# Earlier RMS norm for the next pass, moved norm buffers, interleaved final tiles, and merged HGRN difference instructions

A Trainium2 kernel in raw Bass, reviewed for correctness before it was run.

## The reference

~~~python
import math
import jax
import jax.numpy as jnp
from jax import lax
import numpy as np
D_MODEL = 1024
BATCH = 1
SEQ = 1024
DEPTH = 2
DEC_BATCH = 8
DEC_SEQ = 4
PAST_LEN = 8192
PAGE_SIZE = 128
MIX_W = D_MODEL
N_MIXERS = 4
BRANCH_W = MIX_W // N_MIXERS
S5_CH = 16
S5_GROUPS = BRANCH_W // S5_CH
S5_STATE = 64
HGRN_HEADS = 4
HGRN_DK = 64
HGRN_DV = BRANCH_W // HGRN_HEADS
MLSTM_HEADS = 4
MLSTM_DH = BRANCH_W // MLSTM_HEADS
RET_HEADS = 4
RET_DK = 32
RET_DV = BRANCH_W // RET_HEADS
ROPE_BASE = 10000.0
CHUNK = 64
EPS = 1e-6
LOGI_PAD = -1e30
PROJ_SIZES = (
    BRANCH_W, BRANCH_W,
    HGRN_HEADS * HGRN_DK, HGRN_HEADS * HGRN_DK, BRANCH_W, BRANCH_W,
    BRANCH_W, BRANCH_W, BRANCH_W, BRANCH_W, MLSTM_HEADS, MLSTM_HEADS, BRANCH_W,
    RET_HEADS * RET_DK, RET_HEADS * RET_DK, BRANCH_W, BRANCH_W,
)
D_IN = sum(PROJ_SIZES)
kernel_name = 'hymba_style_s5_hgrn2_mlstm_retnet_step'
def rmsnorm(x, w):
    xf = x.astype(jnp.float32)
    xf = xf * lax.rsqrt(jnp.mean(xf * xf, axis=-1, keepdims=True) + EPS)
    return (xf * w.astype(jnp.float32)).astype(x.dtype)
def head_norm(o):
    mu = jnp.mean(o, axis=-1, keepdims=True)
    var = jnp.mean(jnp.square(o - mu), axis=-1, keepdims=True)
    return (o - mu) * lax.rsqrt(var + EPS)
def to_heads(t, n_heads):
    b, l, _ = t.shape
    return t.reshape(b, l, n_heads, -1).transpose(0, 2, 1, 3)
def from_heads(t):
    b, h, l, d = t.shape
    return t.transpose(0, 2, 1, 3).reshape(b, l, h * d)
def pad_time(t, pad, value=0.0):
    widths = [(0, 0)] * t.ndim
    widths[2] = (0, pad)
    return jnp.pad(t, widths, constant_values=value)
def to_blocks(t, n_blk, c):
    b, h = t.shape[:2]
    return jnp.moveaxis(t.reshape((b, h, n_blk, c) + t.shape[3:]), 2, 0)
def rotary(t, pos):
    half = t.shape[-1] // 2
    inv_freq = ROPE_BASE ** (-jnp.arange(half, dtype=jnp.float32) / half)
    ang = pos.astype(jnp.float32)[:, None] * inv_freq[None, :]
    cos, sin = jnp.cos(ang), jnp.sin(ang)
    t1, t2 = t[..., :half], t[..., half:]
    return jnp.concatenate([t1 * cos - t2 * sin, t1 * sin + t2 * cos], axis=-1)
def chunked_gated_recurrence(q, k, v, log_f, s0):
    b_, h_, l_, _ = q.shape
    c = min(CHUNK, l_)
    n_blk = -(-l_ // c)
    pad = n_blk * c - l_
    if pad:
        q, k, v, log_f = (pad_time(t, pad) for t in (q, k, v, log_f))
    scalar_decay = log_f.shape[-1] == 1
    idx = jnp.arange(c)
    causal = idx[:, None] >= idx[None, :]
    def step(s, inp):
        qc, kc, vc, gc = inp
        cum = jnp.cumsum(gc, axis=2)
        inter = jnp.einsum('bhtk,bhkv->bhtv', qc * jnp.exp(cum), s)
        rel = cum[:, :, :, None, :] - cum[:, :, None, :, :]
        decay = jnp.exp(jnp.where(causal[:, :, None], rel, -jnp.inf))
        if scalar_decay:
            scores = jnp.einsum('bhtk,bhsk->bhts', qc, kc) * decay[..., 0]
        else:
            scores = jnp.einsum('bhtk,bhtsk,bhsk->bhts', qc, decay, kc)
        o = inter + jnp.einsum('bhts,bhsv->bhtv', scores, vc)
        last = cum[:, :, -1:, :]
        s = jnp.exp(last[:, :, 0, :])[..., None] * s + jnp.einsum('bhsk,bhsv->bhkv', kc * jnp.exp(last - cum), vc)
        return s, o
    s_fin, o = lax.scan(step, s0, tuple(to_blocks(t, n_blk, c) for t in (q, k, v, log_f)))
    o = jnp.moveaxis(o, 0, 2).reshape(b_, h_, n_blk * c, -1)[:, :, :l_]
    return o, s_fin
def mlstm_chunked(q, k, v, log_i, log_f, c0, n0, m0):
    b_, h_, l_, _ = q.shape
    c = min(CHUNK, l_)
    n_blk = -(-l_ // c)
    pad = n_blk * c - l_
    if pad:
        q, k, v, log_f = (pad_time(t, pad) for t in (q, k, v, log_f))
        log_i = pad_time(log_i, pad, LOGI_PAD)
    idx = jnp.arange(c)
    causal = idx[:, None] >= idx[None, :]
    def step(carry, inp):
        cs, ns, ms = carry
        qc, kc, vc, ic, fc = inp
        cum = jnp.cumsum(fc, axis=-1)
        w_prev = cum + ms[..., None]
        log_d = jnp.where(causal, cum[..., :, None] - cum[..., None, :] + ic[..., None, :], -jnp.inf)
        m_t = jnp.maximum(w_prev, jnp.max(log_d, axis=-1))
        d_mat = jnp.exp(log_d - m_t[..., None])
        s_prev = jnp.exp(w_prev - m_t)
        scores = jnp.einsum('bhtk,bhsk->bhts', qc, kc) * d_mat
        num = s_prev[..., None] * jnp.einsum('bhtk,bhkv->bhtv', qc, cs) + jnp.einsum('bhts,bhsv->bhtv', scores, vc)
        den = s_prev * jnp.einsum('bhtk,bhk->bht', qc, ns) + jnp.sum(scores, axis=-1)
        h = num / jnp.maximum(jnp.abs(den), jnp.exp(-m_t))[..., None]
        m_new = m_t[..., -1]
        w_k = jnp.exp(cum[..., -1:] - cum + ic - m_new[..., None])
        carry_scale = jnp.exp(cum[..., -1] + ms - m_new)
        cs = carry_scale[..., None, None] * cs + jnp.einsum('bhs,bhsk,bhsv->bhkv', w_k, kc, vc)
        ns = carry_scale[..., None] * ns + jnp.einsum('bhs,bhsk->bhk', w_k, kc)
        return (cs, ns, m_new), h
    (c_fin, n_fin, m_fin), h = lax.scan(
        step, (c0, n0, m0), tuple(to_blocks(t, n_blk, c) for t in (q, k, v, log_i, log_f)))
    h = jnp.moveaxis(h, 0, 2).reshape(b_, h_, n_blk * c, -1)[:, :, :l_]
    return h, c_fin, n_fin, m_fin
def s5_mixer(u, h0_re, h0_im, lam_re, lam_im, b_re, b_im, c_re, c_im, d_skip, log_dt, w_glu):
    bsz, l_, _ = u.shape
    f32 = jnp.float32
    lam = lax.complex(lam_re.astype(f32), lam_im.astype(f32))
    dt = jnp.exp(log_dt.astype(f32))[:, None]
    a_bar = jnp.exp(lam * dt)
    b_bar = ((a_bar - 1.0) / lam)[:, :, None] * lax.complex(b_re.astype(f32), b_im.astype(f32))
    c_mat = lax.complex(c_re.astype(f32), c_im.astype(f32))
    ug = u.reshape(bsz, l_, S5_GROUPS, S5_CH).astype(jnp.complex64)
    bu = jnp.einsum('gpc,blgc->blgp', b_bar, ug)
    bu = bu.at[:, 0].add(a_bar * lax.complex(h0_re.astype(f32), h0_im.astype(f32)))
    a_all = jnp.broadcast_to(a_bar, bu.shape)
    def combine(e1, e2):
        a1, x1 = e1
        a2, x2 = e2
        return a2 * a1, a2 * x1 + x2
    _, h = lax.associative_scan(combine, (a_all, bu), axis=1)
    y = jnp.real(jnp.einsum('gcp,blgp->blgc', c_mat, h)).reshape(bsz, l_, BRANCH_W) + d_skip.astype(f32) * u
    y = jax.nn.gelu(y)
    y = y * jax.nn.sigmoid(y @ w_glu.astype(f32))
    return y, jnp.real(h[:, -1]), jnp.imag(h[:, -1])
def trunk(x, pos, states, params):
    s5_re, s5_im, hg_s, ml_c, ml_n, ml_m, rt_s = states
    (norm_w, w_in, w_out, final_norm_w, lam_re, lam_im, b_re, b_im, c_re, c_im,
     s5_d, s5_log_dt, s5_w_glu, hgrn_lb_logits, mlstm_b_i, mlstm_b_f) = params
    f32 = jnp.float32
    split_points = [int(v) for v in np.cumsum(PROJ_SIZES)[:-1]]
    lower_bounds = jnp.cumsum(jax.nn.softmax(hgrn_lb_logits.astype(f32), axis=0), axis=0)
    lower_bounds = lower_bounds - lower_bounds[0]
    ret_log_decay = jnp.log(1.0 - 2.0 ** (-5.0 - jnp.arange(RET_HEADS, dtype=f32)))
    new = [[] for _ in range(7)]
    for l in range(DEPTH):
        h = rmsnorm(x, norm_w[l])
        proj = jnp.einsum('bld,de->ble', h, w_in[l]).astype(f32)
        (s5_x, s5_g, hg_q, hg_f, hg_i, hg_g, ml_q, ml_k, ml_v, ml_o, ml_i, ml_f, ml_g,
         rt_q, rt_k, rt_v, rt_g) = jnp.split(proj, split_points, axis=-1)
        s5_out, s5_hre, s5_him = s5_mixer(s5_x, s5_re[l], s5_im[l], lam_re[l], lam_im[l], b_re[l], b_im[l],
                                          c_re[l], c_im[l], s5_d[l], s5_log_dt[l], s5_w_glu[l])
        lb = lower_bounds[l].reshape(HGRN_HEADS, 1, HGRN_DK)
        hq = jax.nn.silu(to_heads(hg_q, HGRN_HEADS))
        log_f = jnp.logaddexp(jnp.log(lb), jnp.log1p(-lb) + jax.nn.log_sigmoid(to_heads(hg_f, HGRN_HEADS)))
        hk = -jnp.expm1(log_f)
        ho, hg_new = chunked_gated_recurrence(hq, hk, to_heads(hg_i, HGRN_HEADS), log_f, hg_s[l].astype(f32))
        hg_out = from_heads(head_norm(ho))
        mq = to_heads(ml_q, MLSTM_HEADS)
        mk = to_heads(ml_k, MLSTM_HEADS) * (MLSTM_DH ** -0.5)
        mv = to_heads(ml_v, MLSTM_HEADS)
        log_ig = (ml_i + mlstm_b_i[l].astype(f32)).transpose(0, 2, 1)
        log_fg = jax.nn.log_sigmoid(ml_f + mlstm_b_f[l].astype(f32)).transpose(0, 2, 1)
        mh, mc_new, mn_new, mm_new = mlstm_chunked(mq, mk, mv, log_ig, log_fg, ml_c[l].astype(f32),
                                                   ml_n[l].astype(f32), ml_m[l].astype(f32))
        ml_out = from_heads(head_norm(jax.nn.sigmoid(to_heads(ml_o, MLSTM_HEADS)) * mh))
        rq = rotary(to_heads(rt_q, RET_HEADS), pos)
        rk = rotary(to_heads(rt_k, RET_HEADS), pos) * (RET_DK ** -0.5)
        rv = to_heads(rt_v, RET_HEADS)
        log_g = jnp.broadcast_to(ret_log_decay[None, :, None, None], rq.shape[:3] + (1,))
        ro, rt_new = chunked_gated_recurrence(rq, rk, rv, log_g, rt_s[l].astype(f32))
        rt_out = from_heads(head_norm(ro))
        mixed = jnp.concatenate([s5_out * jax.nn.silu(s5_g), hg_out * jax.nn.silu(hg_g),
                                 ml_out * jax.nn.silu(ml_g), rt_out * jax.nn.silu(rt_g)], axis=-1)
        x = x + jnp.einsum('ble,ed->bld', mixed.astype(x.dtype), w_out[l])
        for lst, val in zip(new, (s5_hre, s5_him, hg_new, mc_new, mn_new, mm_new, rt_new)):
            lst.append(val)
    y = rmsnorm(x, final_norm_w)
    return y, [jnp.stack(v, axis=0) for v in new]
def setup_inputs(seed: int = 0) -> dict:
    key = jax.random.key(seed)
    ks = jax.random.split(key, 24)
    f32 = jnp.float32
    def nrm(k, shape, s):
        return jax.random.normal(k, shape, f32) * s
    return {
        'x_prompt': nrm(ks[0], (BATCH, SEQ, D_MODEL), 1.0),
        'x_sample': nrm(ks[1], (DEC_BATCH, DEC_SEQ, D_MODEL), 1.0),
        'state_s5_re': nrm(ks[2], (DEPTH, DEC_BATCH, S5_GROUPS, S5_STATE), 0.5),
        'state_s5_im': nrm(ks[3], (DEPTH, DEC_BATCH, S5_GROUPS, S5_STATE), 0.5),
        'state_hgrn': nrm(ks[4], (DEPTH, DEC_BATCH, HGRN_HEADS, HGRN_DK, HGRN_DV), 0.5),
        'state_mlstm_C': nrm(ks[5], (DEPTH, DEC_BATCH, MLSTM_HEADS, MLSTM_DH, MLSTM_DH), 0.5),
        'state_mlstm_n': nrm(ks[6], (DEPTH, DEC_BATCH, MLSTM_HEADS, MLSTM_DH), 0.5),
        'state_mlstm_m': nrm(ks[7], (DEPTH, DEC_BATCH, MLSTM_HEADS), 1.0),
        'state_ret': nrm(ks[8], (DEPTH, DEC_BATCH, RET_HEADS, RET_DK, RET_DV), 0.5),
        'norm_w': 1.0 + nrm(ks[9], (DEPTH, D_MODEL), 0.02),
        'w_in': nrm(ks[10], (DEPTH, D_MODEL, D_IN), D_MODEL ** -0.5),
        'w_out': nrm(ks[11], (DEPTH, MIX_W, D_MODEL), 0.5 * MIX_W ** -0.5),
        'final_norm_w': 1.0 + nrm(ks[12], (D_MODEL,), 0.02),
        's5_lambda_re': -0.5 + nrm(ks[13], (DEPTH, S5_GROUPS, S5_STATE), 0.01),
        's5_lambda_im': math.pi * jnp.arange(S5_STATE, dtype=f32) + nrm(ks[14], (DEPTH, S5_GROUPS, S5_STATE), 0.01),
        's5_B_re': nrm(ks[15], (DEPTH, S5_GROUPS, S5_STATE, S5_CH), (2 * S5_CH) ** -0.5),
        's5_B_im': nrm(ks[16], (DEPTH, S5_GROUPS, S5_STATE, S5_CH), (2 * S5_CH) ** -0.5),
        's5_C_re': nrm(ks[17], (DEPTH, S5_GROUPS, S5_CH, S5_STATE), (2 * S5_STATE) ** -0.5),
        's5_C_im': nrm(ks[18], (DEPTH, S5_GROUPS, S5_CH, S5_STATE), (2 * S5_STATE) ** -0.5),
        's5_D': nrm(ks[19], (DEPTH, BRANCH_W), 1.0),
        's5_log_dt': jax.random.uniform(ks[20], (DEPTH, S5_GROUPS), f32, math.log(1e-3), math.log(1e-1)),
        's5_w_glu': nrm(ks[21], (DEPTH, BRANCH_W, BRANCH_W), BRANCH_W ** -0.5),
        'hgrn_lb_logits': nrm(ks[22], (DEPTH, HGRN_HEADS * HGRN_DK), 1.0),
        'mlstm_b_i': nrm(ks[23], (DEPTH, MLSTM_HEADS), 0.1),
        'mlstm_b_f': jnp.linspace(3.0, 6.0, MLSTM_HEADS, dtype=f32)[None, :] + nrm(jax.random.fold_in(ks[23], 1), (DEPTH, MLSTM_HEADS), 0.1),
    }
def reference(x_prompt, x_sample, state_s5_re, state_s5_im, state_hgrn, state_mlstm_C, state_mlstm_n,
              state_mlstm_m, state_ret, norm_w, w_in, w_out, final_norm_w, s5_lambda_re, s5_lambda_im,
              s5_B_re, s5_B_im, s5_C_re, s5_C_im, s5_D, s5_log_dt, s5_w_glu, hgrn_lb_logits,
              mlstm_b_i, mlstm_b_f):
    f32 = jnp.float32
    params = (norm_w, w_in, w_out, final_norm_w, s5_lambda_re, s5_lambda_im, s5_B_re, s5_B_im,
              s5_C_re, s5_C_im, s5_D, s5_log_dt, s5_w_glu, hgrn_lb_logits, mlstm_b_i, mlstm_b_f)
    bp, lp = x_prompt.shape[0], x_prompt.shape[1]
    zero_states = (
        jnp.zeros((DEPTH, bp, S5_GROUPS, S5_STATE), f32),
        jnp.zeros((DEPTH, bp, S5_GROUPS, S5_STATE), f32),
        jnp.zeros((DEPTH, bp, HGRN_HEADS, HGRN_DK, HGRN_DV), f32),
        jnp.zeros((DEPTH, bp, MLSTM_HEADS, MLSTM_DH, MLSTM_DH), f32),
        jnp.zeros((DEPTH, bp, MLSTM_HEADS, MLSTM_DH), f32),
        jnp.zeros((DEPTH, bp, MLSTM_HEADS), f32),
        jnp.zeros((DEPTH, bp, RET_HEADS, RET_DK, RET_DV), f32),
    )
    pos_prompt = jnp.arange(lp, dtype=jnp.int32)
    pos_sample = PAST_LEN + jnp.arange(x_sample.shape[1], dtype=jnp.int32)
    y_prompt, (p_s5_re, p_s5_im, p_hgrn, p_mlstm_C, p_mlstm_n, p_mlstm_m, p_ret) = trunk(
        x_prompt, pos_prompt, zero_states, params)
    sample_states = (state_s5_re, state_s5_im, state_hgrn, state_mlstm_C, state_mlstm_n, state_mlstm_m, state_ret)
    y_sample, (d_s5_re, d_s5_im, d_hgrn, d_mlstm_C, d_mlstm_n, d_mlstm_m, d_ret) = trunk(
        x_sample, pos_sample, sample_states, params)
    return (y_prompt, y_sample,
            p_s5_re, p_s5_im, p_hgrn, p_mlstm_C, p_mlstm_n, p_mlstm_m, p_ret,
            d_s5_re, d_s5_im, d_hgrn, d_mlstm_C, d_mlstm_n, d_mlstm_m, d_ret)
_drawn_inputs = setup_inputs
def setup_inputs(seed=0):
    import zlib
    import numpy as np
    out = dict(_drawn_inputs(seed))
    spreads = {}
    factors = {}
    for name, (base, spread) in spreads.items():
        noise = np.random.default_rng([zlib.crc32(name.encode()), seed]).standard_normal(out[name].shape)
        drawn = base * np.exp(spread * noise) if base else spread * noise
        out[name] = jnp.asarray(drawn.astype(out[name].dtype))
    for name, factor in factors.items():
        out[name] = (out[name] * factor).astype(out[name].dtype)
    return out
~~~

## The kernel before

This version passed the check below.

Parts that the change does not touch are left out, as marked.

~~~python
from contextlib import ExitStack
import numpy as np
import concourse.bass as bass
from concourse import mybir
F32 = mybir.dt.float32
F32R = mybir.dt.float32r
U8 = mybir.dt.uint8
ALU = mybir.AluOpType
ACT = mybir.ActivationFunctionType
AX = mybir.AxisListType.X
P = 128
D = 1024
KT = D // P
SEQ, DEPTH, NB, DSEQ = 1024, 2, 8, 4
PAST = 8192
HALF = SEQ // 2
TS = NB * DSEQ
W = HALF + TS
WP = HALF + P
CH = 128
NCH = HALF // CH
WC = 264
D_IN = 3592
EPS = 1e-6
BLOCKS = [
# ... lines 26 to 33 left out
BLOCK = {b[0]: b for b in BLOCKS}
class Signal:
    def __init__(self, nc, ctx, name, keys, unit=1):
        self.sem = ctx.enter_context(nc.semaphore(name))
# ... lines 38 to 45 left out
class Chain:
    def __init__(self, nc, ctx, name):
        self.sem, self.n = ctx.enter_context(nc.semaphore(name)), 0
# ... lines 49 to 62 left out
def pieces_of_block(n, name):
# ... lines 64 to 66 left out
    return [(n, name) + k for k in kinds]
def weave(a, b):
    def groups(steps):
        out = []
# ... lines 71 to 86 left out
def make_plan(parts):
    passes = range(2 * DEPTH)
    def project(n, br, after=None):
        out, late = [], []
        for b in BLOCKS:
# ... lines 92 to 97 left out
        return out + late
    def mix(n, br):
        if br not in parts:
            return []
# ... lines 102 to 115 left out
        return out + [((br, n, cs[-1]), "D")]
    def norm(n):
        return [(("norm", n), t) for t in range(NCH + n % 2)]
    def outs(n):
        return [(("out", n), (n, b, t)) for b in range(4) for t in range(NCH + n % 2)]
    def s5set(l):
        return [(("s5set", l), x) for x in ("c", "v", "w", "s")] if "s5" in parts else []
    def s5(n, stages):
        return [(("s5", n), x) for x in stages] if "s5" in parts else []
    plan = norm(0) + weave(project(0, "hg", {"hg_f": [(("hgpre", 0), None)]}), s5set(0)[:2]) + s5set(0)[2:]
    head = mix(0, "hg")
    for n in passes:
        plan += weave(head, project(n, "ml", {"ml_ifg": [(("mlpre", n), None)]}))
        plan += [(("mlpre", n), "store")] if "ml" in parts else []
        plan += weave(mix(n, "ml"), project(n, "rt"))
        half = project(n, "s5", {"s5_x": s5(n, "u")})
        if n + 1 in passes:
            plan += weave(mix(n, "rt"), half + s5(n, "w"))
            plan += weave(s5(n, "ysgz"), norm(n + 1) + project(n + 1, "hg", {"hg_f": [(("hgpre", n + 1), None)]}))
            head = mix(n + 1, "hg")
            k = head.index((("hg", n + 1, 0), "D")) if head else 0
            sets = s5set(1) if n == 0 else []
            plan += weave(outs(n), head[:2] + sets[:1] + head[2:k] + sets[1:])
            head = head[k:]
        else:
            last = [(("final",), t) for t in range(2 * NCH + 1)]
            plan += weave(mix(n, "rt"), half + s5(n, "wys")) + s5(n, "gz") + weave(outs(n), last[:NCH]) + last[NCH:]
    return plan
LEVELS = [64, 32, 16, 8, 4, 2, 1]
NL = len(LEVELS)
SLEV = [2, 1]
CONST = {}
def constants():
    p = np.arange(P)[:, None]
    t = np.arange(P)[None, :]
    same = (np.arange(TS)[:, None] // DSEQ == np.arange(TS)[None, :] // DSEQ)
    tri = np.arange(TS)[None, :] >= np.arange(TS)[:, None]
    first = np.ones(W, np.float32)
    first[0:HALF:CH] = 0
# ... lines 155 to 198 left out
def trunk_kernel(nc, inp, out, parts=("hg", "ml", "rt", "s5")):
    plan = make_plan(parts)
    ctx = ExitStack()
    with ctx:
        def sb(name, shape, dt=F32):
            return ctx.enter_context(nc.sbuf_tensor(name, shape, dt))
# ... lines 205 to 275 left out
        psum = ctx.enter_context(nc.psum_tensor("psum", [P, 8, 512], F32))
        PB = [Bank(nc, ctx, f"proj{i}", [k for k in proj_uses if bank_of[k] == i], psum[:, i, :]) for i in range(3)]
# ... lines 278 to 301 left out
        ST = sb("ST", [P, 4, CH])
# ... lines 303 to 312 left out
        QE = sb("QE", [P, NL, 2, 64])
# ... lines 314 to 319 left out
            def __init__(self, name, size):
                self.t, self.at, self.size, self.name = sb(name, [P, size]), 0, size, name
            def take(self, *shape, rows=P):
                n = int(np.prod(shape))
                v = self.t[0:rows, self.at:self.at + n]
                self.at += n
                assert self.at <= self.size, (self.name, self.at)
                if len(shape) > 1:
                    names = "abcd"[:len(shape)]
                    v = v.rearrange(f"p ({' '.join(names)}) -> p {' '.join(names)}", **dict(zip(names[1:], shape[1:])))
                return v
        R1, R2 = Carve("r1", 8896), Carve("r2", 10200)
        xt, normw = R1.take(2, D), R1.take(D)
        cm_wide = R1.take(inp["c_masks"].shape[1])
        R1.at = 0
        hq, hk, hcum = R1.take(2, W), R1.take(2, W), R1.take(2, W)
        hv, hgate = R1.take(5, 256), R1.take(5, 256)
        at = R1.at
        E, QD = R1.take(10, 2, CH), R1.take(2, 2, CH)
        R1.at = at
        hf, hu = R1.take(2, W), R1.take(2, W)
        R1.at = 0
        rq, rk = R1.take(4, W), R1.take(W)
        rv, rgate = R1.take(5, 256), R1.take(5, 256)
        rtab, rtmp = R1.take(4, W), R1.take(2, HALF)
        mq, mk = R2.take(4, W), R2.take(2, W)
        mvv, mo, mgate = R2.take(5, 4, 65), R2.take(5, 256), R2.take(5, 256)
        ifc = R2.take(5, 8)
        rows = R2.take(5, W, rows=4)
        G_, SP_, M_, WK_, A_ = range(5)
        R2.at = 0
        cB, cBb, cCn, cCT = R2.take(2, 8, 16), R2.take(2, 8, 16), R2.take(2, 2, P), R2.take(2, 8, 16)
        cV, cW = R2.take(2, 8, 9, 16), R2.take(2, 8, 8, 16)
        cE = R2.take(2, 8, 64)
        at = R2.at
        ct = [R2.take(8 * 9 * 16) for _ in range(2)]
        R2.at = at
        cWT = R2.take(8, 2, P)
# ... lines 358 to 387 left out
        Tm = nc.dram_tensor("Tm", (DEPTH, 16, P, P), F32, kind="Internal").ap()
        WTm = nc.dram_tensor("WTm", (DEPTH, P, 16 * P), F32, kind="Internal").ap()
        VTm = nc.dram_tensor("VTm", (DEPTH, P, 2, 8, P), F32, kind="Internal").ap()
        Em = nc.dram_tensor("Em", (DEPTH, P, 1024), F32, kind="Internal").ap()
        ud = nc.dram_tensor("ud", (256, W), F32, kind="Internal").ap()
        yd = nc.dram_tensor("yd", (256, W), F32, kind="Internal").ap()
        gate_of = {"hg": hgate, "rt": rgate, "ml": mgate}
        x1 = nc.dram_tensor("x1", (SEQ + TS, D), F32, kind="Internal").ap()
        x2 = nc.dram_tensor("x2", (SEQ + TS, D), F32, kind="Internal").ap()
# ... lines 397 to 472 left out
        def piece_psum(key):
            if BLOCK[key[1]][3] == "ch":
                width = HALF if key[0] % 2 == 0 else W // 2
                c0 = width * key[3]
                return PB[bank_of[key]].t[:, 0:width], c0, width
            lo, hi = (0, P) if key[2] < NCH else (P - TS, P)
            return PB[bank_of[key]].t[lo:hi, 0:BLOCK[key[1]][2]], key[2], hi - lo
        def before(keys, key, back=1):
            i = keys.index(key)
            return keys[i - back] if i >= back else None
        def split_after(s, part):
            if s[0] == "norm":
                return part == NCH - 1 and s[1] == 0
            i = None
            if s[0] == "proj" and part == ("mm", pieces_of_block(*s[1:])[0]):
                i = w_loads.index(s[1:]) + 1
            if s[0] == "out" and part[1:] == (3, 1):
                i = w_loads.index((s[1], "wo", 3)) + 1
            return i is not None and i < len(w_loads) and w_loads[i][1] != "wo"
        def levels(c):
            return LEVELS if c < NCH else SLEV
        def split(ap, w):
            return ap.rearrange("p (n g w) -> p n g w", g=2, w=w)
        ctx.enter_context(nc.allow_non_contiguous_dma(reason="a few small rows of parameters and states"))
        block = ctx.enter_context(nc.Block())
        @block.sync
        def _(sp):
            loads = list(w_loads)
            def load_weights():
# ... lines 502 to 515 left out
                sp.dma_start(wraw[:, wslot[k], :, 0:width], src.rearrange("(k p) c -> p k c", p=P)
                             ).then_inc(*wr_in[wslot[k]].inc(k))
            def load_until(i):
                while loads and len(w_loads) - len(loads) <= i:
                    load_weights()
            def load_x(k):
# ... lines 522 to 527 left out
                if prev is not None:
                    if prev in final_tiles:
                        sp.wait_ge(*y_out[tslot[prev]].at(prev))
                    else:
                        sp.wait_ge(*PB[bank_of[("norm",) + prev + (1,)]].full.at(("norm",) + prev + (1,)))
                sp.dma_start(xt[0:P if t != (NCH if n != "final" else 2 * NCH) else TS, tslot[k], :], src).then_inc(*xt_in[tslot[k]].inc(k))
            def stored(n):
                for s in range(3):
                    ks = [k for k in out_pieces if k[0] <= n and oslot[k] == s]
                    sp.wait_ge(*xo_out[s].at(ks[-1]))
            def norm_weights(n):
                src = inp["final_norm_w"] if n == "final" else inp["norm_w"][n // 2]
                sp.dma_start(normw[:, :], src.rearrange("(o d) -> o d", o=1).broadcast_to([P, D])).then_inc(*nw_in.inc(n))
            norm_weights(0)
            load_x((0, 0))
            sp.dma_start(const[:, :], inp["c_packed"]).then_inc(*const_in.inc(0))
            sp.dma_start(cm_wide, inp["c_masks"]).then_inc(*const_in.inc(1))
            sp.dma_start(lb[:, 0:4].rearrange("p (l j) -> p l j", l=2),
                         inp["hgrn_lb_logits"].rearrange("l (j p) -> p l j", p=P)).then_inc(*const_in.inc(2))
            sp.dma_start(gb[:, 0:2], inp["mlstm_b_i"].rearrange("l h -> h l")).then_inc(*const_in.inc(3))
            sp.dma_start(gb[:, 2:4], inp["mlstm_b_f"].rearrange("l h -> h l")).then_inc(*const_in.inc(4))
            load_x((0, 1))
            if s5n:
                v3 = lambda i: s5v[:, i, :].rearrange("p (l q) -> p l q", l=DEPTH)
                for l in range(DEPTH):
                    sp.dma_start(v3(0)[:, l], inp["s5_lambda_re"][l].rearrange("(q a) p -> (a p) q", a=2)).then_inc(*vec_in.inc(4 * l))
                    sp.dma_start(v3(1)[:, l], inp["s5_lambda_im"][l].rearrange("(q a) p -> (a p) q", a=2)).then_inc(*vec_in.inc(4 * l + 1))
                    for a in range(2):
                        sp.dma_start(v3(2)[64 * a:64 * a + 64, l], inp["s5_log_dt"][l].rearrange("(o q a) -> a o q", a=2, o=1)[a].broadcast_to([64, 8])
                                     ).then_inc(*vec_in.inc(4 * l + 2 + a))
                sp.dma_start(s5d[:, :, :], inp["s5_D"].rearrange("l (j p) -> p l j", p=P)).then_inc(*vec_in.inc(8))
            def permuted(ap, t):
                a = ap.rearrange("(g c) w -> c g w", c=16)
                return a[:, :, t * 64:(t + 1) * 64] if t < 8 else a[:, :, HALF + (t - 8) * NB:HALF + (t - 7) * NB]
            for s, part in plan:
                if s[0] == "s5set" and part == "c":
                    l = s[1]
                    if l:
                        sp.wait_ge(*s5_dve.at(("s5", 0, "mixed")))
                    for ri, nm in enumerate(("re", "im")):
                        sp.dma_start(cB[:, ri], inp["s5_B_" + nm][l].rearrange("(q a) p c -> (a p) q c", a=2)).then_inc(*set_in.inc(s + (ri,)))
# ... lines 569 to 588 left out
                elif s[0] == "s5" and part == "u":
# ... lines 590 to 597 left out
                    if mls:
                        sp.wait_ge(*y_done.at(mls[-1]))
                        sp.wait_ge(*aux.full.at(mls[-1] + ("mixed",)))
                        if odd:
# ... lines 602 to 637 left out
                        sp.dma_start(permuted(yd, t), src).then_inc(*s5_y.inc(s + (t,)))
                    sp.wait_ge(*s5_y.at(s + (nt - 1,)))
                    sp.dma_start(yT[:, :, 0:Wn], yd[:, 0:Wn].rearrange("(j p) w -> p j w", p=P)).then_inc(*s5_in["Y"].inc(s))
                    if odd:
                        for ri, nm in enumerate(("re", "im")):
                            sp.dma_start(out["p_s5_" + nm][l, 0].rearrange("(q a) p -> (a p) q", a=2), s5x[:, ri, :]).then_inc(*s5_out.inc(s + (ri, "p")))
                            for b in range(NB):
                                sp.dma_start(out["d_s5_" + nm][l, b].rearrange("(q a) p -> (a p) q", a=2), sXf[:, ri, :, b]).then_inc(*s5_out.inc(s + (ri, b)))
                elif s[0] == "norm":
                    n = s[1]
                    if part == 0:
                        if n >= 1:
                            ks = [m for m in mixes if m[1] < n and m[0] != "ml"]
                            if ks:
                                sp.wait_ge(*y_done.at(ks[-1]))
                                sp.wait_ge(*upd.free.at([k for k in upd_keys if k[:3] == ks[-1]][-1]))
                        if n >= 2:
                            stored(n - 2)
                        if n:
                            norm_weights(n)
                            load_x((n, 0))
                            load_x((n, 1))
                        else:
                            load_until([k[0] for k in w_loads].index(n) + 1)
                    elif part + 1 in tiles_of(n):
                        load_x((n, part + 1))
                elif s[0] == "proj" and part == ("mm", pieces_of_block(*s[1:])[0]):
                    n = s[1]
                    load_until(w_loads.index(s[1:]) + 2)
                    if s[2] == "ml_ifg" and n % 2:
                        if n // 2:
                            sp.wait_ge(*pre_dve.at(("mlpre", n - 2, 0)))
                        sp.dma_start(m0[:, :], inp["state_mlstm_m"][n // 2].rearrange("b h -> h b")).then_inc(*m_in.inc(n // 2))
                    if s[2] == "rt_qk":
                        m = [m for m in hg_mixes if m[1] == n]
                        if m:
                            sp.wait_ge(*y_done.at(m[-1]))
                        else:
                            sp.wait_ge(*PB[bank_of[("norm", n, tiles_of(n)[-1], 1)]].full.at(("norm", n, tiles_of(n)[-1], 1)))
                        sp.dma_start(rtab, inp["c_rot"][n % 2].rearrange("p (k w) -> p k w", k=4)).then_inc(*tab_in.inc(n))
                elif s[0] == "mlpre" and part == "store" and s[1] % 2:
                    l = s[1] // 2
                    sp.wait_ge(*pre_dve.at(s + (0,)))
                    sp.dma_start(out["d_mlstm_m"][l].rearrange("b h -> h b"),
                                 rows[:, M_, HALF + DSEQ - 1:W:DSEQ]).then_inc(*m_out.inc((l, 0)))
                    sp.dma_start(out["p_mlstm_m"][l].rearrange("b h -> h b"), rows[:, M_, HALF - 1:HALF]).then_inc(*m_out.inc((l, 1)))
                elif s in samples and part in ("B0", "D"):
# ... lines 685 to 723 left out
                elif s[0] == "out":
# ... lines 725 to 730 left out
                    if prev is not None:
                        sp.wait_ge(*xo_out[slot].at(prev))
                    c = slice(k[1] * 256, (k[1] + 1) * 256)
                    sp.dma_start(xo[0:chunk_len(k[2]), slot, :], x_src(n, k[2])[:, c]).then_inc(*xo_in[slot].inc(k))
                    for kk in ([ks[i - 2]] if i >= 2 else []) + (ks[-2:] if i == len(ks) - 1 else []):
                        sp.wait_ge(*xo_sum.at(kk))
                        sp.dma_start(x_rows(x1 if n < 2 else x2, n, kk[2])[:, kk[1] * 256:(kk[1] + 1) * 256],
                                     xo[0:chunk_len(kk[2]), oslot[kk], :]).then_inc(*xo_out[oslot[kk]].inc(kk))
                elif s[0] == "final":
                    k = ("final", part)
                    if part == 0:
                        stored(2 * DEPTH - 2)
                        norm_weights("final")
                    if part == NCH:
                        stored(2 * DEPTH - 1)
                    load_x(k)
                    for t in ([part - 1] if part else []) + ([part] if part == 2 * NCH else []):
                        kk = ("final", t)
                        sp.wait_ge(*h_done.at(kk))
                        dst = (out["y_sample"].rearrange("b s d -> (b s) d") if t == 2 * NCH
                               else out["y_prompt"][0, t * P:(t + 1) * P, :])
                        sp.dma_start(dst, xt[0:TS if t == 2 * NCH else P, tslot[kk], :]).then_inc(*y_out[tslot[kk]].inc(kk))
            for sgl in [*y_out, ss_out, ps_out, m_out, s5_out]:
                if sgl.fired:
                    sp.wait_ge(*sgl.at(sgl.keys[-1]))
        @block.gpsimd
        def _(pool):
# ... lines 758 to 762 left out
            def split_low():
# ... lines 764 to 769 left out
                nc.gpsimd.tensor_tensor(wlo[:, hslot[b], :, 0:width], wraw[:, wslot[b], :, 0:width],
                                        whi[:, hslot[b], :, 0:width].bitcast(F32), ALU.subtract).then_inc(*wlo_done.inc(b))
            def power(k):
                s = tslot[k]
# ... lines 774 to 777 left out
            for s, part in plan:
# ... lines 779 to 785 left out
                if s[0] == "s5" and part == "u":
# ... lines 787 to 793 left out
                    if mls:
                        pool.wait_ge(*y_done.at(mls[-1]))
                        pool.wait_ge(*aux.full.at(mls[-1] + ("mixed",)))
                    nc.gpsimd.memset(U[0:64, :, 64:72], 0.0).then_inc(*s5_clear.inc(s))
                elif s in mixes and part == "C":
                    T = chunk_len(s[2])
# ... lines 800 to 807 left out
        def _(act):
# ... lines 809 to 886 left out
            for s, part in plan:
# ... lines 888 to 970 left out
                elif s[0] == "hgpre":
# ... lines 972 to 985 left out
                    if n // 2:
                        nc.scalar.activation(u, cum, ACT.Exp).then_inc(*act_done.inc())
                    nc.scalar.activation(kk, f, ACT.Exp).then_inc(*pre_act.inc(s + (1,)))
                    if n // 2:
                        act.wait_ge(*pre_dve.at(s + (1,)))
# ... lines 991 to 1011 left out
                elif s in mixes and part == "A0":
                    n, c = s[1:]
                    T = chunk_len(c)
                    act.wait_ge(*hg_diff.at(s))
                    for v in ([E[:, 0:8]] if c < NCH else [E[:, 0:2], E[:, 7:8]]):
                        v = v[:, :, :, 0:T]
# ... lines 1018 to 1020 left out
                        for j in range(2):
                            nc.scalar.activation(v[:, :, j], v[:, :, j], ACT.Exp, scale=-1.0).then_inc(*act_done.inc())
                    nc.scalar.activation(E[:, 8, :, 0:T], hcum[:, :, cols(c)], ACT.Exp).then_inc(*hg_exp.inc(s))
                elif s in mixes and part == "B0":
                    br, n, c = s
                    T = chunk_len(c)
                    turn, tk = aux.t, s + ("turn",)
                    if before(mixes, s):
                        act.wait_ge(*y_done.at(before(mixes, s)))
                    act.wait_ge(*aux.full.at(tk))
                    if br == "ml":
# ... lines 1032 to 1058 left out
                elif s in mixes and part == "D":
                    br, n, c = s
                    T = chunk_len(c)
# ... lines 1062 to 1068 left out
        def _(dve):
# ... lines 1070 to 1077 left out
            settle()
            nc.vector.tensor_tensor(lb[:, 4:6], lb[:, 0:2], mx, ALU.subtract).then_inc(*dve_done.inc())
            nc.vector.tensor_tensor(lb[:, 6:8], lb[:, 2:4], mx, ALU.subtract).then_inc(*lb_done.inc("diff"))
            dve.wait_ge(*lb_exp.at("in"))
            nc.vector.tensor_tensor(mx, lb[:, 4:6], lb[:, 6:8], ALU.add).then_inc(*dve_done.inc())
# ... lines 1083 to 1102 left out
            def take_piece(k):
# ... lines 1104 to 1138 left out
                if k == last_piece[k[:2]]:
                    settle()
                    nc.vector.memset(small[0:1, 63:64], 0.0).then_inc(*rot_done.inc(n))
            for s, part in plan:
                if s[0] == "norm":
# ... lines 1144 to 1150 left out
                    for g in range(2):
# ... lines 1152 to 1155 left out
                        nc.vector.tensor_tensor(hlo[:, 4 * g:4 * g + 4, c], bank.t.rearrange("p (k c) -> p k c", k=4)[:, :, 0:r],
                                                hhi[:, 4 * g:4 * g + 4, c].bitcast(F32), ALU.subtract).then_inc(*bank.free.inc(u))
                elif s[0] == "proj" and part[0] == "mm":
                    n = s[1]
                    if part[1] == (n, "ml_ifg", 0):
                        if n:
                            dve.wait_ge(*y_done.at([m for m in mixes if m[1] < n and m[0] == "ml"][-1]))
                        if s5n and n < 2:
                            dve.wait_ge(*set_out.at(("s5set", n, 10)))
# ... lines 1165 to 1175 left out
                elif s[0] == "s5set" and part in ("c", "v"):
# ... lines 1177 to 1179 left out
                    def cmul(o, a, b, t, u, conj=False, neg=False):
# ... lines 1181 to 1188 left out
                        if neg:
                            nc.vector.scalar_tensor_tensor(o[1], t, -1.0, u, ALU.mult, ALU.subtract).then_inc(*dve_done.inc())
                        else:
                            tt(o[1], t, u, ALU.add)
# ... lines 1193 to 1328 left out
                elif s[0] == "s5" and part == "w":
# ... lines 1330 to 1333 left out
                    if not odd:
                        if n:
                            dve.wait_ge(*s5_out.at(("s5", n - 1, 1, NB - 1)))
                        nc.vector.memset(s5x[:, :, :], 0.0).then_inc(*dve_done.inc())
                    wr, wi = (scores.t[:, i, :].rearrange("p (q b) -> p q b", q=8) for i in range(2))
# ... lines 1339 to 1370 left out
                    if odd:
                        dve.wait_ge(*s5_xi.at(s + (1, NB - 1)))
                        dve.wait_ge(*upd.full.at(s + ("w",)))
                        A = [s5c[:, l, i, :].rearrange("p (q o) -> p q o", o=1).broadcast_to([P, 8, NB]) for i in range(2)]
# ... lines 1375 to 1420 left out
                elif s[0] == "hgpre":
# ... lines 1422 to 1424 left out
                    for j in range(2):
                        nc.vector.scalar_tensor_tensor(cum[:, j], f[:, j], 0.0, u[:, j], ALU.min, ALU.subtract).then_inc(*dve_done.inc())
                    settle()
                    nc.vector.tensor_tensor(f, cum, f, ALU.subtract).then_inc(*pre_dve.inc(s + (0,)))
                    dve.wait_ge(*pre_act.at(s + (1,)))
                    if n // 2:
                        for j in range(2):
                            nc.vector.tensor_scalar(u[:, j], u[:, j], lb[:, 2 + j:3 + j], lb[:, j:j + 1], ALU.mult, ALU.add).then_inc(*dve_done.inc())
                            nc.vector.tensor_scalar(kk[:, j], kk[:, j], lb[:, 2 + j:3 + j], None, ALU.mult).then_inc(*dve_done.inc())
                        settle()
                        nc.vector.tensor_scalar(u, u, 2.0 ** -60, None, ALU.max).then_inc(*pre_dve.inc(s + (1,)))
# ... lines 1436 to 1444 left out
                elif s[0] == "mlpre" and part is None:
# ... lines 1446 to 1448 left out
                    lf, cum, m, g, a = (rows[:, i, 0:Wn] for i in (SP_, WK_, M_, G_, A_))
                    nc.vector.scalar_tensor_tensor(lf, lf, 0.0, m, ALU.min, ALU.subtract).then_inc(*dve_done.inc())
                    if n % 2 == 0:
                        if n:
# ... lines 1453 to 1470 left out
                    settle()
                    nc.vector.tensor_tensor(g, g, cum, ALU.subtract).then_inc(*dve_done.inc())
                    nc.vector.tensor_tensor(a, cum, m, ALU.subtract).then_inc(*dve_done.inc())
                    nc.vector.tensor_copy(mp[:, 1:NCH], rows[:, M_, CH - 1:HALF - 1:CH]).then_inc(*dve_done.inc())
                    nc.vector.tensor_copy(gb[:, 4:5], rows[:, M_, HALF - 1:HALF]).then_inc(*dve_done.inc())
                    settle()
                    def per_chunk(slot, lo, hi, w):
                        return rows[:, slot, lo:hi].rearrange("p (c w) -> p c w", w=w)
                    for lo, hi, w, prev in ((0, HALF, CH, mp), (HALF, W, DSEQ, m0))[:1 + n % 2]:
                        k = (hi - lo) // w
                        nc.vector.tensor_tensor(per_chunk(SP_, lo, hi, w), per_chunk(A_, lo, hi, w),
                                                prev[:, :].rearrange("p (c o) -> p c o", o=1).broadcast_to([4, k, w]), ALU.add).then_inc(*dve_done.inc())
                        nc.vector.tensor_tensor(per_chunk(WK_, lo, hi, w), per_chunk(G_, lo, hi, w),
                                                per_chunk(A_, lo, hi, w)[:, :, w - 1:w].broadcast_to([4, k, w]), ALU.add).then_inc(*dve_done.inc())
                    settle()
                    nc.vector.memset(small[0:4, 62:63], 0.0).then_inc(*pre_dve.inc(s + (0,)))
                elif s in mixes and part == "A0":
                    n, c = s[1:]
                    T, cc = chunk_len(c), cols(c)
                    if c:
                        dve.wait_ge(*scores.full.at(("hg", n, c - 1, 1)))
                    for i, w in enumerate(levels(c)):
                        for j in range(2):
                            x = hcum[:, j, cc].rearrange("p (n w) -> p n w", w=2 * w)
                            mid = x[:, :, w - 1:w].broadcast_to([P, T // (2 * w), 2 * w])
                            nc.vector.tensor_tensor(E[:, i, j, 0:T].rearrange("p (n w) -> p n w", w=2 * w), x, mid, ALU.subtract).then_inc(*dve_done.inc())
                    L = CH if c < NCH else DSEQ
                    for j in range(2):
                        x = hcum[:, j, cc].rearrange("p (n w) -> p n w", w=L)
                        nc.vector.tensor_tensor(E[:, 7, j, 0:T].rearrange("p (n w) -> p n w", w=L), x,
                                                x[:, :, L - 1:L].broadcast_to([P, T // L, L]), ALU.subtract).then_inc(*(hg_diff.inc(s) if j else dve_done.inc()))
                    nc.vector.tensor_tensor(E[:, 9, :, 0:T], hq[:, :, cc], hk[:, :, cc], ALU.mult).then_inc(*dve_done.inc())
                elif s in mixes and part == "A1":
                    n, c = s[1:]
                    T, cc = chunk_len(c), cols(c)
                    nb, L = (1, CH) if c < NCH else (NB, DSEQ)
                    prev = before(mixes, s)
                    if prev:
                        dve.wait_ge(*outb.full.at(prev))
                    if c in (0, NCH):
                        nc.vector.memset(QD, 0.0).then_inc(*dve_done.inc())
                    settle()
                    dve.wait_ge(*hg_exp.at(s))
                    nc.vector.tensor_copy(hdec[:, :, 0:nb], E[:, 8, :, L - 1:T:L]).then_inc(*dve_done.inc())
                    for i, w in enumerate(levels(c)):
                        ks = [v.rearrange("p j (n g w) -> p j n g w", g=2, w=w)[:, :, :, 0] for v in (E[:, i, :, 0:T], hk[:, :, cc])]
                        nc.vector.tensor_tensor(ks[0], ks[0], ks[1], ALU.mult).then_inc(*dve_done.inc())
                    nc.vector.tensor_tensor(E[:, 7, :, 0:T], E[:, 7, :, 0:T], hk[:, :, cc], ALU.mult).then_inc(*dve_done.inc())
                    for par in range(2):
                        r = slice(par * 64, par * 64 + 64)
                        nc.vector.tensor_tensor(QD[r, :, par, 0:T], E[r, 8, :, 0:T], hq[r, :, cc], ALU.mult).then_inc(*dve_done.inc())
                    q_side(c, 0)
                    nc.vector.memset(small[0:1, 61:62], 0.0).then_inc(*hg_prod.inc(s + (0,)))
                elif s in mixes and part in ("B0", "B1"):
                    br, n, c = s
                    T = chunk_len(c)
# ... lines 1527 to 1530 left out
                    if br == "hg":
# ... lines 1532 to 1548 left out
                        if j:
                            dve.wait_ge(*aux.free.at(s + ("turn",)))
                            settle()
                            nc.vector.copy_predicated(stt[0:T, :, 0:T], cm[0:T, NL * 64 + 32:NL * 64 + 32 + T].rearrange("p (o t) -> p o t", o=1).broadcast_to([T, 4, T]),
                                                      small[0:T, 0:4].rearrange("p (h o) -> p h o", o=1).broadcast_to([T, 4, T])).then_inc(*st_done.inc(s))
                    elif br == "rt":
                        dve.wait_ge(*scores.full.at(s + (0,)))
# ... lines 1556 to 1570 left out
                elif s in mixes and part == "C":
# ... lines 1572 to 1583 left out
                    if br == "ml":
# ... lines 1585 to 1587 left out
                        nc.vector.tensor_tensor(num, scores.t[0:T, 0, 0:260].rearrange("p (h v) -> p h v", h=4),
                                                small[0:T, 4:8].rearrange("p (h o) -> p h o", o=1).broadcast_to([T, 4, 65]), ALU.mult).then_inc(*scores.free.inc(s + (1,)))
                        dve.wait_ge(*scores.free.at(s + (1,)))
                        nc.vector.tensor_tensor(num, num, outb.t[0:T, 0:260].rearrange("p (h v) -> p h v", h=4), ALU.add).then_inc(*outb.free.inc(s))
# ... lines 1592 to 1599 left out
                        settle()
                        nc.vector.tensor_tensor(yf, yf, den.rearrange("p (h o) -> p h o", o=1).broadcast_to([T, 4, 64]), ALU.mult).then_inc(*dve_done.inc())
                        settle()
                        src = yf
# ... lines 1604 to 1612 left out
                    for h in range(4):
                        nc.vector.scalar_tensor_tensor(yf[:, h, :], src[:, h, :], mv[0:T, h, 0:1], gate[:, h, :], ALU.subtract, ALU.mult).then_inc(
                            *(outb.free.inc(s) if h == 3 and br != "ml" else dve_done.inc()))
                    if nb == 1:
# ... lines 1617 to 1621 left out
                        else:
                            S = S_hg if br == "hg" else S_ml
# ... lines 1624 to 1628 left out
                    else:
                        for h in range(4):
# ... lines 1631 to 1634 left out
                            nc.vector.tensor_tensor(ex[0:TS, :].rearrange("p (b v) -> p b v", b=NB),
                                                    vs.rearrange("p (o v) -> p o v", o=1).broadcast_to([TS, NB, 64]),
                                                    C("bmask").rearrange("p (b o) -> p b o", o=1).broadcast_to([TS, NB, 64]), ALU.mult).then_inc(*vexp_done.inc(s + (h,)))
                        dve.wait_ge(*scores.full.at(s + ("su",)))
                        for j in range(1 if br == "rt" else 2):
# ... lines 1640 to 1642 left out
                            else:
                                dec = (hdec[:, j, :] if br == "hg" else small[:, 16 + NB * j:16 + NB * j + NB])
                                nc.vector.tensor_tensor(sv, sv, dec.rearrange("p (b o) -> p b o", o=1).broadcast_to([P, NB, dv]), ALU.mult).then_inc(*dve_done.inc())
                                settle()
                            nc.vector.tensor_tensor(sst[:, j, :, 0:64], sst[:, j, :, 0:64], scores.t[:, j, :].rearrange("p (b v) -> p b v", b=NB), ALU.add).then_inc(
# ... lines 1648 to 1662 left out
                    dve.wait_ge(*rs_done.at(s))
                    nc.vector.tensor_tensor(yf, yf, rs[0:T, :].rearrange("p (h o) -> p h o", o=1).broadcast_to([T, 4, 64]), ALU.mult).then_inc(*y_done.inc(s))
                elif s[0] == "out":
                    k = part
# ... lines 1667 to 1673 left out
                elif s[0] == "final":
                    dve.wait_ge(*nw_in.at("final"))
                    scale_rows(("final", part))
        @block.tensor
        def _(pe):
            pe.wait_ge(*const_in.at(4))
            pe.wait_ge(*pool_setup.at("all"))
            for s, part in plan:
# ... lines 1682 to 1816 left out
                elif s in mixes and part in ("B0", "B1", "C"):
# ... lines 1818 to 1857 left out
                    if part == "B0":
                        if br == "hg":
                            pe.wait_ge(*hg_prod.at(s + (0,)))
                        elif br == "rt":
                            pe.wait_ge(*rot_done.at(n))
                        else:
                            pe.wait_ge(*pre_dve.at(("mlpre", n, 0)))
# ... lines 1865 to 1898 left out
                    elif before(upd_keys, s + ("U",)):
                        pe.wait_ge(*upd.free.at(before(upd_keys, s + ("U",))))
                    pe.wait_ge(*st_done.at(s))
                    outb.claim(pe, s)
# ... lines 1903 to 1948 left out
                elif s in mixes and part == "D":
                    br, n, c = s
                    T = chunk_len(c)
                    pe.wait_ge(*y_done.at(s))
                    xk = s + ("mixed",)
                    aux.claim(pe, xk)
# ... lines 1955 to 1957 left out
                elif s[0] == "out":
                    n, k = s[1], part
                    if k == outs_of(n)[0]:
                        if s5n:
                            pe.wait_ge(*s5_dve.at(("s5", n, "mixed")))
                        done = [k for k in aux_keys if k[0] != "s5set" and k[1] <= n]
                        if done:
# ... lines 1965 to 1975 left out
OUTPUTS = {
# ... lines 1977 to 1984 left out
def kernel(**inputs):
# ... lines 1986 to 1991 left out
    inp = {k: nc.dram_tensor("in_" + k, a.shape, mybir.dt.from_np(a.dtype), kind="ExternalInput").ap() for k, a in arrays.items()}
    out = {k: nc.dram_tensor("out_" + k, shape, F32, kind="ExternalOutput").ap() for k, shape in OUTPUTS.items()}
# ... lines 1994 to 1997 left out
~~~

## The change

The change fills idle time between passes. The next pass's norm runs while the retention mixes of the current pass are still in progress, so `xt` and `normw` move onto the rotary scratch, which is dead once rotation is done. The last output tiles are woven with the final norm, each final tile from `NCH` on waiting only for its own four stored pieces. The first weights load and split earlier, and the per-`j` subtractions of HGRN part A0 become one instruction per level.

~~~diff
--- before.py
+++ after.py
@@ -129,18 +129,22 @@
         plan += [(("mlpre", n), "store")] if "ml" in parts else []
         plan += weave(mix(n, "ml"), project(n, "rt"))
         half = project(n, "s5", {"s5_x": s5(n, "u")})
         if n + 1 in passes:
-            plan += weave(mix(n, "rt"), half + s5(n, "w"))
-            plan += weave(s5(n, "ysgz"), norm(n + 1) + project(n + 1, "hg", {"hg_f": [(("hgpre", n + 1), None)]}))
+            plan += weave(mix(n, "rt"), half + norm(n + 1))
+            plan += weave(s5(n, "wysgz"), project(n + 1, "hg", {"hg_f": [(("hgpre", n + 1), None)]}))
             head = mix(n + 1, "hg")
             k = head.index((("hg", n + 1, 0), "D")) if head else 0
             sets = s5set(1) if n == 0 else []
             plan += weave(outs(n), head[:2] + sets[:1] + head[2:k] + sets[1:])
             head = head[k:]
         else:
-            last = [(("final",), t) for t in range(2 * NCH + 1)]
-            plan += weave(mix(n, "rt"), half + s5(n, "wys")) + s5(n, "gz") + weave(outs(n), last[:NCH]) + last[NCH:]
+            last, o = [(("final",), t) for t in range(2 * NCH + 1)], outs(n)
+            k = 3 * (NCH + 1)
+            tail = o[k:k + 2]
+            for t in range(NCH + 1):
+                tail += o[k + 2 + t:k + 3 + t] + last[NCH + t:NCH + t + 1]
+            plan += weave(mix(n, "rt"), half + s5(n, "wys")) + s5(n, "gz") + weave(o[:k], last[:NCH]) + tail
     return plan
 LEVELS = [64, 32, 16, 8, 4, 2, 1]
 NL = len(LEVELS)
 SLEV = [2, 1]
@@ -328,9 +332,8 @@
                     names = "abcd"[:len(shape)]
                     v = v.rearrange(f"p ({' '.join(names)}) -> p {' '.join(names)}", **dict(zip(names[1:], shape[1:])))
                 return v
         R1, R2 = Carve("r1", 8896), Carve("r2", 10200)
-        xt, normw = R1.take(2, D), R1.take(D)
         cm_wide = R1.take(inp["c_masks"].shape[1])
         R1.at = 0
         hq, hk, hcum = R1.take(2, W), R1.take(2, W), R1.take(2, W)
         hv, hgate = R1.take(5, 256), R1.take(5, 256)
@@ -340,9 +343,12 @@
         hf, hu = R1.take(2, W), R1.take(2, W)
         R1.at = 0
         rq, rk = R1.take(4, W), R1.take(W)
         rv, rgate = R1.take(5, 256), R1.take(5, 256)
+        at = R1.at
         rtab, rtmp = R1.take(4, W), R1.take(2, HALF)
+        R1.at = at
+        xt, normw = R1.take(2, D), R1.take(D)
         mq, mk = R2.take(4, W), R2.take(2, W)
         mvv, mo, mgate = R2.take(5, 4, 65), R2.take(5, 256), R2.take(5, 256)
         ifc = R2.take(5, 8)
         rows = R2.take(5, W, rows=4)
@@ -481,9 +487,9 @@
             i = keys.index(key)
             return keys[i - back] if i >= back else None
         def split_after(s, part):
             if s[0] == "norm":
-                return part == NCH - 1 and s[1] == 0
+                return part == 1 and s[1] == 0
             i = None
             if s[0] == "proj" and part == ("mm", pieces_of_block(*s[1:])[0]):
                 i = w_loads.index(s[1:]) + 1
             if s[0] == "out" and part[1:] == (3, 1):
@@ -546,8 +552,9 @@
                          inp["hgrn_lb_logits"].rearrange("l (j p) -> p l j", p=P)).then_inc(*const_in.inc(2))
             sp.dma_start(gb[:, 0:2], inp["mlstm_b_i"].rearrange("l h -> h l")).then_inc(*const_in.inc(3))
             sp.dma_start(gb[:, 2:4], inp["mlstm_b_f"].rearrange("l h -> h l")).then_inc(*const_in.inc(4))
             load_x((0, 1))
+            load_until(1)
             if s5n:
                 v3 = lambda i: s5v[:, i, :].rearrange("p (l q) -> p l q", l=DEPTH)
                 for l in range(DEPTH):
                     sp.dma_start(v3(0)[:, l], inp["s5_lambda_re"][l].rearrange("(q a) p -> (a p) q", a=2)).then_inc(*vec_in.inc(4 * l))
@@ -646,20 +653,15 @@
                 elif s[0] == "norm":
                     n = s[1]
                     if part == 0:
                         if n >= 1:
-                            ks = [m for m in mixes if m[1] < n and m[0] != "ml"]
-                            if ks:
-                                sp.wait_ge(*y_done.at(ks[-1]))
-                                sp.wait_ge(*upd.free.at([k for k in upd_keys if k[:3] == ks[-1]][-1]))
+                            sp.wait_ge(*rot_done.at(n - 1))
                         if n >= 2:
                             stored(n - 2)
                         if n:
                             norm_weights(n)
                             load_x((n, 0))
                             load_x((n, 1))
-                        else:
-                            load_until([k[0] for k in w_loads].index(n) + 1)
                     elif part + 1 in tiles_of(n):
                         load_x((n, part + 1))
                 elif s[0] == "proj" and part == ("mm", pieces_of_block(*s[1:])[0]):
                     n = s[1]
@@ -740,10 +742,11 @@
                     k = ("final", part)
                     if part == 0:
                         stored(2 * DEPTH - 2)
                         norm_weights("final")
-                    if part == NCH:
-                        stored(2 * DEPTH - 1)
+                    for b in range(4) if part >= NCH else ():
+                        kk = (2 * DEPTH - 1, b, part - NCH)
+                        sp.wait_ge(*xo_out[oslot[kk]].at(kk))
                     load_x(k)
                     for t in ([part - 1] if part else []) + ([part] if part == 2 * NCH else []):
                         kk = ("final", t)
                         sp.wait_ge(*h_done.at(kk))
@@ -1488,18 +1491,13 @@
                     n, c = s[1:]
                     T, cc = chunk_len(c), cols(c)
                     if c:
                         dve.wait_ge(*scores.full.at(("hg", n, c - 1, 1)))
-                    for i, w in enumerate(levels(c)):
-                        for j in range(2):
-                            x = hcum[:, j, cc].rearrange("p (n w) -> p n w", w=2 * w)
-                            mid = x[:, :, w - 1:w].broadcast_to([P, T // (2 * w), 2 * w])
-                            nc.vector.tensor_tensor(E[:, i, j, 0:T].rearrange("p (n w) -> p n w", w=2 * w), x, mid, ALU.subtract).then_inc(*dve_done.inc())
-                    L = CH if c < NCH else DSEQ
-                    for j in range(2):
-                        x = hcum[:, j, cc].rearrange("p (n w) -> p n w", w=L)
-                        nc.vector.tensor_tensor(E[:, 7, j, 0:T].rearrange("p (n w) -> p n w", w=L), x,
-                                                x[:, :, L - 1:L].broadcast_to([P, T // L, L]), ALU.subtract).then_inc(*(hg_diff.inc(s) if j else dve_done.inc()))
+                    for i, w in [*enumerate(levels(c)), (7, None)]:
+                        blk, at = (2 * w, w) if w else ((CH if c < NCH else DSEQ),) * 2
+                        x, e = (v.rearrange("p j (n w) -> p j n w", w=blk) for v in (hcum[:, :, cc], E[:, i, :, 0:T]))
+                        nc.vector.tensor_tensor(e, x, x[:, :, :, at - 1:at].broadcast_to([P, 2, T // blk, blk]), ALU.subtract).then_inc(
+                            *(dve_done.inc() if w else hg_diff.inc(s)))
                     nc.vector.tensor_tensor(E[:, 9, :, 0:T], hq[:, :, cc], hk[:, :, cc], ALU.mult).then_inc(*dve_done.inc())
                 elif s in mixes and part == "A1":
                     n, c = s[1:]
                     T, cc = chunk_len(c), cols(c)
~~~

## The check

The check is the build for the chip, then a run in the instruction-level simulator with its race detector on. The run must end, and the outputs must be finite and agree with the reference within bounds. The ways it can end:

A. it passes
B. a data race: two accesses to the same memory (SBUF, PSUM or DRAM) that nothing orders, a PSUM bank conflict among them
C. a semaphore race: a wait that different increments can meet, or an increment or clear that is not ordered with a wait and can change what the wait sees
D. deadlock or hang: instructions wait on each other for ever, whether the build finds the cycle, the simulator stops, or the run times out
E. NaN or inf turns up in an output or on the way
F. wrong values: finite, but they differ from the reference by more than the check allows
G. a read of memory that was never written or still holds another tile's data, or an access out of bounds
H. the build refuses the kernel: no space, an operand or instruction that the hardware rules do not allow, or a check of the builder such as low-precision accumulation
I. the chip stops the program with an error

## The review, before the run

**R1 overlay.**
- Offsets with W = 544: `rq` 0–2176, `rk` to 2720, `rv` to 4000, `rgate` to 5280, `rtab` to 7456, `rtmp` to 8480.
- The new `xt` is 5280–7328 and `normw` is 7328–8352, inside 8896. Neither touches `rq`, `rk`, `rv` or `rgate`, which the concurrent retention mixes read.
- The earlier owners are `rtab` and `rtmp`. SP now waits `rot_done.at(n - 1)`, which DVE raises after `settle()` following the last `rt_qk` piece.
- Older users of the range, `hf`, `hu`, `E` and `hgate`, finished before the `rtab` load, which waits for the last `hg` `y_done`.

**The dropped wait.** SP no longer waits for the last `rt` `y_done` and `upd.free`. That wait also kept the next `hq`, `hk`, `hv` and `hgate` from overwriting `rq` to `rgate`.
- Another chain replaces it. `mix(n, "rt")` ends in part D, where PE executes `pe.wait_ge(*y_done.at(s))`.
- `project(n + 1, "hg")` comes later in the plan, so its matmuls issue after that wait and after PE's own reads of `rq`, `rk` and `rv`.
- Piece evacuations wait for those matmuls. DVE's `rgate` reads precede `y_done`. This closes.

**xt and normw against hf, hu, E.** These writes follow hg projection matmuls. PE runs every norm transpose first, and each transpose follows the row scaling. Reuse of an `xt` slot still waits on the bank `full` of the previous tile.

**hhi and hlo.** `half + norm(n + 1)` puts all s5 projection matmuls before the transposes on PE. Evacuation waits for the transposes, so pass n operands are not overwritten early.

**cm_wide.** It moves to offset 0, under `hq`. The mask slice used by `copy_predicated` ends at 448 + 32 + 128 = 608 columns, far below 5280. The first `hq` write depends on PE, and PE waits for the constants and `pool_setup`.

**Input readiness.** Norm 2 and norm 3 read `x1`. `stored(0)` and `stored(1)` still cover it, and those stores are earlier in SP order.

**Final tail.** There are 20 outs and k = 15.
- The tail is o15, o16, o17, f4, o18, f5, o19, f6, f7, f8.
- SP stores piece i−2 at out i, so f4 needs piece 15 (stored at o17), f5 needs 16 (at o18), and f6 to f8 need 17 to 19 (all at o19).
- At o19, SP waits `xo_sum` of 18 and 19. DVE reaches them after f4 and f5, whose loads SP has already issued, so there is no cycle.
- All four column blocks of each tile are waited. One slot holds one store at a time, so the `xo_out` values are unambiguous.

**A0.**
- The patterns are [P, 2, n, blk], three free dimensions, as A1 already uses for `tensor_tensor`.
- Level w reads column w−1 of 2w. Entry 7 reads column L−1 of L, with L = 128 or 4. The arithmetic matches the old loops.
- `hg_diff` still rises once per chunk, on the last difference. `dve_done` is counted as emitted.

**Weights.** `load_until(1)` is the same bound as the old expression for pass 0. `split_after` still fires once in norm 0, at part 1, which exists. The first two loads need no earlier split.

**Engine order.** s5 `w` moves after the retention mix for every engine alike. Its `scores` and `upd` uses were already woven with mixes, so key lists presumably follow the plan. SP's waits at norm part p concern part p−1 or earlier plan items.

**Least trusted place.** Norm now overlaps retention mixes, where it formerly overlapped s5 stages. The omitted ScalarE, Pool and DVE norm code may use scratch, such as a sum-of-squares output or columns of `small`, that a mix also uses or that now lies under `xt` or `normw`. The `R1.take` calls shown include no such buffer, and nothing shown indicates sharing, but no shown line excludes it. The next doubt is an omitted user of `rtmp` on an engine other than DVE.

Chances: A 0.68, B 0.13, C 0.02, D 0.05, E 0.01, F 0.05, G 0.02, H 0.03, I 0.01.

Forecast: A

## The result

The version passed the check.

## Which parts matter

Each of these was run through the same check:

- the change without its part at lines 133 to 134 (from `plan += weave(mix(n, "rt"), half + s5(n, "w"))`) of the kernel before: passed the check
- the change without its part at lines 650 to 661 (from `ks = [m for m in mixes if m[1] < n and m[0] != "ml"]`) of the kernel before: deadlocked ("DeadlockException: Deadlock detected! / simulate(): machine quiescent with 17 timeline(s) still parked — deadlock: /   core 0 I-10401: parked on SemWait { wait: SyncWait { sync_type: semaphore, id: 120, ant_name: Some("h_done"), wait_mode: sem_ge_imm, wait_value: Some(5), wait_reg: None }, receive_overhead_ns: 12 }")
- the change without its part at lines 744 to 1501 (from `if part == NCH:`) of the kernel before: deadlocked ("DeadlockException: Deadlock detected! / simulate(): machine quiescent with 16 timeline(s) still parked — deadlock: /   core 0 I-1015: parked on SemWait { wait: SyncWait { sync_type: semaphore, id: 133, ant_name: Some("xo_out0"), wait_mode: sem_ge_imm, wait_value: Some(384), wait_reg: None }, receive_overhead_ns: 0 }")

## Why

The change moves steps earlier in a plan that every engine walks in order. It holds because the two waits that would have pointed forwards were replaced or narrowed with them; two of the runs show that restoring the part with either one deadlocks.

**Norm inside the retention mixes.** The plan now has `weave(mix(n, "rt"), half + norm(n + 1))`.
- At norm part 0 SP waits `rot_done.at(n - 1)`. DVE raises that after the last piece of one block of the rt projection (`rt_qk`, as the review reads it), which belongs to the previous `weave`, so the wait looks backwards in the plan.
- With the old wait in its place (that run also restored the old `load_until` of norm 0, which asks for the same bound as `load_until(1)`), the run deadlocked on `h_done` at value 5. Pass 0 has NCH = 4 norm tiles, so with one increment per tile, 5 is tile 0 of pass 1.
- In plan order that tile sits among the rt mixes. An engine waiting for it cannot reach the last rt chunk, whose part C raises `y_done`.
- SP, at the same norm step, would wait for exactly that `y_done` before loading `xt`, so the two wait on each other. The message does not name the engine, and the body of `weave` is left out, so the exact interleaving is inferred.

**The new place of `xt` and `normw`.** A mere removal of the wait would not have been enough while `xt` and `normw` lay at columns 0 to 3072, over `rq`, `rk` and the start of `rv`.
- The buffers now take columns 5280 to 8352 of R1, after `rgate` ends at 5280 and over `rtab` and `rtmp` (5280 to 8480), which are dead after `rot_done`.
- Leaving `xt` at 0 with the new wait would let SP write over operands that the mixes still read (not run).
- The later `hq`, `hk`, `hv` and `hgate` writes are held by PE: part D has `pe.wait_ge(*y_done.at(s))`, and the hg projection follows it in the plan.

The plan lines alone do not decide the result: with the old plan lines and the new wait and layout, the run passed.

**The final tail.** With k = 15 the tail is o15, o16, o17, f4, o18, f5, o19, f6, f7, f8.
- SP stores piece i − 2 at out i, and the last three at o19. Final tile f4 needs o15, stored at o17; f5 needs o16, stored at o18; f6 to f8 need o17 to o19, stored at o19. Each of these waits for a store looks backwards in SP's own order.
- With `stored(2 * DEPTH - 1)` kept at f4, the run deadlocked on `xo_out0` at 384. There are 16 + 20 + 16 + 20 = 72 pieces over three slots, so 24 stores of 16 each make 384: the last store of slot 0.
- If slots go round in turn, that store is o17's. SP is both waiter and holder: it waits at f4 and would issue the store only at o19, later in its own program.
- That run also restored the old A0. The cycle needs only the final wait, so it says nothing against either form of A0.

**A0.** Per level the blocks, the broadcast column and the subtraction are the same as before, and `hg_diff` still rises once per chunk, on the last difference.

No run isolates the carve, the merged A0, `load_until(1)` or the earlier split. The full version passed with all of them in.

## On a chip

No run on a chip is shown. The final tiles read back DRAM rows after waiting for the store's semaphore, which the Trainium skill ("DMA: Bandwidth & Descriptors") says is sound only at the full count of 16; the code keeps one such semaphore per `xo` slot and waits for the previous store before reusing the slot. How close the chip's activation results come to the simulator's is settled by nothing shown.

## The review in hindsight

The forecast was right. Two steps decided it. The first replaced the dropped wait by a named chain: `pe.wait_ge(*y_done.at(s))` in part D, with the hg projection later in the plan. The second counted the tail out with k = 15 and matched each final tile to the out step that stores its last piece. The run with the old `stored(2 * DEPTH - 1)` confirms that the place of each store in the tail matters.

The line "SP's waits at norm part p concern part p−1 or earlier plan items" is the rule that separates this version from the norm deadlock, and it was stated correctly, though in one sentence near the end; the bullets on the final tail apply the same rule to the final tiles.

One thing was not said: the old `y_done` wait could not have stayed at the new position of the norm. The review treated its removal as a loss of ordering to be made good, and did not note that keeping it would close a cycle. The main reserve, shared scratch in lines left out, turned out empty.

## What to carry to other kernels

When a step is moved earlier in a plan that all engines walk in order, check each wait inside it: what it waits for must not need, through any engine's program order, something that the waiting engine does after the wait. An event of a later plan step is the first suspect. A wait that was harmless at the old place can close a cycle at the new one, as both deadlocked runs show. When one engine both issues stores and waits for them, number the steps and find where each awaited store is issued. When a wait is weakened for this reason, check that the memory it used to protect has moved or is held by another chain.
